# A change to a kernel

A Trainium2 kernel in raw Bass. Each change is traced through the code before it is run; then its result is given, and at the end why.

## The inputs

From the reference program:

~~~python
D_MODEL = 1024
BATCH = 1
SEQ = 512
DEPTH = 2
HEAD_DIM = 64
FOURIER_WIDTH = D_MODEL // 4
FOURIER_CH = HEAD_DIM
N_FOURIER_GROUPS = FOURIER_WIDTH // FOURIER_CH
ATTN_WIDTH = D_MODEL // 2
N_Q_HEADS = ATTN_WIDTH // HEAD_DIM
N_KV_HEADS = 2
KV_WIDTH = N_KV_HEADS * HEAD_DIM
MEM_WIDTH = D_MODEL // 4
N_MEM_HEADS = MEM_WIDTH // HEAD_DIM
N_MEM = 256
MIX_WIDTH = FOURIER_WIDTH + ATTN_WIDTH + MEM_WIDTH
IN_WIDTH = FOURIER_WIDTH + ATTN_WIDTH + 2 * KV_WIDTH + MEM_WIDTH
WINDOW = 128
BLOCK = 128
ROPE_THETA = 10000.0
D_FF = -(-8 * D_MODEL // (3 * 256)) * 256
EPS = 1e-6
NEG_INF = -1e30
D_FF_2 = 2816
NORM_EPS = 1e-6
LRU_WIDTH = 512
LRU_HEADS = 8
LRU_HEAD_DIM = LRU_WIDTH // LRU_HEADS
LRU_CONV_WIDTH = 4
LRU_C = 8.0
MLA_HEADS = 8
QK_NOPE_DIM = 64
QK_ROPE_DIM = 32
V_HEAD_DIM = 64
Q_LORA_RANK = 384
KV_LORA_RANK = 256
Q_BLOCK = 128
CONV_CH = 512
CONV_WIDTH = 31
N_BRANCH = 3
IN_A = 2 * LRU_WIDTH
IN_B = Q_LORA_RANK + KV_LORA_RANK + QK_ROPE_DIM
def setup_inputs(seed=0):
    out = dict(first_inputs(seed))
    for name, value in second_inputs(seed + 1).items():
        if name != "x":
            out[name + "_2"] = value
    return out
def setup_inputs(seed=0):
    import zlib
    import numpy as np
    out = dict(_drawn_inputs(seed))
    spreads = {}
    factors = {'sink': 8.0,
     'ffn1_norm_2': 8.0,
     'mix_norm_2': 4.463,
     'lru_conv_b_2': 2.886,
     'lru_b_gate_2': 25.369,
     'q_norm_2': 8.0,
     'kv_norm_2': 8.0,
     'conv_dw_b_2': 20.977,
     'conv_ln_g_2': 64.0,
     'conv_ln_b_2': 64.0,
     'conv_b_out_2': 47.665,
     'ffn2_norm_2': 8.0,
     'final_norm_2': 21.48,
     'b_in_2': 2.826}
    for name, (base, spread) in spreads.items():
        noise = np.random.default_rng([zlib.crc32(name.encode()), seed]).standard_normal(out[name].shape)
        drawn = base * np.exp(spread * noise) if base else spread * noise
        out[name] = __import__('jax').numpy.asarray(drawn.astype(out[name].dtype))
    for name, factor in factors.items():
        out[name] = (out[name] * factor).astype(out[name].dtype)
    return out
~~~

## The kernel

This version passes the check below. Parts that the changes do not touch are left out, as marked.

~~~python
from contextlib import ExitStack
import numpy as np
import concourse.bass as bass
from concourse import mybir
F32 = mybir.dt.float32
F32R = mybir.dt.float32r
I32 = mybir.dt.int32
ALU = mybir.AluOpType
ACT = mybir.ActivationFunctionType
P = 128
DEPTH = 2
SEQ = 512
D = 1024
DC = D // P
# ... lines 15 to 18 left out
HEAD = 64
WINDOW_HEADS = 8
# ... lines 21 to 23 left out
LC = LRU // P
# ... lines 25 to 27 left out
QK = 96
# ... lines 29 to 32 left out
IN_C = IN_B + Q_RANK + KV_RANK + PE_DIM
# ... lines 34 to 36 left out
MASKED = -1e30
UNIT = 16 * P
# ... lines 39 to 52 left out
    at, columns = 0, {}
    for name, rows in PARAM_ROWS:
# ... lines 55 to 58 left out
    at = -(-at // P) * P
# ... lines 60 to 78 left out
CONSTS = {}
def constants():
# ... lines 81 to 84 left out
        CONSTS[name] = (sum(p.shape[1] for p in parts), a.shape[1])
# ... lines 86 to 88 left out
    causal = np.where(i[None, :] <= i[:, None], 0.0, MASKED)
# ... lines 90 to 92 left out
    before = np.where(i[None, :] >= i[:, None], 0.0, MASKED)
# ... lines 94 to 112 left out
class Tally:
# ... lines 114 to 118 left out
        self.unit = self.split = self.group = 0
# ... lines 120 to 122 left out
    def one(self, name, by=1):
        self.n[name] = self.n.get(name, 0) + by
        return by
# ... lines 126 to 130 left out
    def next(self, name, by=1):
        self.one(name, by)
        return self.now(name)
    def turns(self, eng, first, end, per_turn, label):
        start = dict(self.n)
        eng.sem_inc(self.carrier, 1)
        with eng.Fori(first, end) as turn:
# ... lines 138 to 143 left out
            for name in set(self.n):
# ... lines 145 to 148 left out
                if made != per_turn.get(name, 0):
                    self.wrong.append((label, name, made, self.eng_name))
# ... lines 151 to 156 left out
SEVEN_ORDER = [(v - (name == "P3"), name) for v in range(N_SEVEN + 1)
               for name in ("P1", "P7", "P3", "P6", "P4", "P2", "P5")
# ... lines 159 to 164 stand in the diff
FF_FOURS = tuple(tuple(range(k, k + 4)) for k in range(0, FC - 2, 4))
FF_UNITS = (FF_FOURS + ((FC - 2, FC - 1),), ((FC - 2, FC - 1),) + FF_FOURS)
PER_TURN = {
    "ffn_in": {"lo_ready": 2, "raw_loaded0": 32, "raw_loaded1": 32},
    "ffn_out": {"hi_ready": 6, "lo_ready": 6, "piece_done": 6, "raw_loaded0": 96, "raw_loaded1": 96,
        "read_out0": 1, "read_out1": 1, "sq_ready": 4, "sq_used": 4},
    "w_out": {"hi_ready": 2, "lo_ready": 2, "piece_done": 2, "raw_loaded0": 32, "raw_loaded1": 32,
        "read_out0": 1, "read_out1": 1},
}
def two_blocks(nc, t, out):
    columns, n_param_tiles = param_columns()
    base = -(-nc.sbuf_base // 64) * 64
    top = [base]
    def place(name, shape, dt=F32, at=None):
        size = 4 * int(np.prod(shape[1:]))
        offset = top[0] if at is None else at
        if at is None:
            top[0] += -(-size // 32) * 32
        return nc.alloc_sbuf_tensor_at(name, shape, dt, offset=offset)
    KB = 1024
    ident = place("ident", [P, P])
    ones = place("ones", [P, P])
    rot_pe = place("rot_pe", [P, P])
    causal = place("causal", [P, SEQ])
    params = place("params", [P, n_param_tiles * P])
    freq = place("freq", [P, 2])
    stats = place("stats", [P, 4, 32])
    sinks = place("sinks", [P, DEPTH * WINDOW_HEADS])
# ... lines 193 to 202 left out
    cosT = place("cosT", [P, SEQ])
    sinT = place("sinT", [P, SEQ])
    X = place("X", [P, 4, SEQ])
    xT = place("xT", [P, DC, SEQ])
    raw = place("raw", [P, 2, UNIT])
    W_HI = top[0]
    w_hi = place("w_hi", [P, 2, UNIT], F32R)
    W_LO = top[0]
    w_lo = place("w_lo", [P, 2, UNIT], F32R)
# ... lines 212 to 215 left out
    REGION_A = top[0]
    a_hi = place("a_hi", [P, DC, SEQ], F32R)
# ... lines 218 to 224 stand in the diff
    h_hi = place("h_hi", [P, FC, SEQ], F32R)
    top[0] += LINE
    H_LO = top[0]
    h_lo = place("h_lo", [P, FC, SEQ], F32R)
    x_tok = place("x_tok", [P, TC, D], at=REGION_B)
# ... lines 230 to 233 left out
    late_hi = place("late_hi", [P, 3, 4 * HALF], F32R, at=REGION_A + 20 * KB + ODD)
    more_hi = place("more_hi", [P, 5, QUAD], F32R, at=REGION_A)
    more_lo = place("more_lo", [P, 5, QUAD], F32R, at=REGION_A + 10 * KB)
# ... lines 237 to 242 stand in the diff
    X_SUMS = {"B11": 1, "T3": 3, "T2": 5, "B12": 6, "T4": 7, "B21": 8, "T1": 9, "B22": 10}
    X_FORMS = {"B11": (seven_x[:, 0, :], seven_x[:, 1, :]), "T3": (seven_x[:, 2, :], seven_x[:, 3, :]),
# ... lines 245 to 247 left out
    A11, A12, A21, A22 = ((slice(0, 4), 0), (slice(4, 8), 0), (slice(0, 4), 1), (slice(4, 8), 1))
    def quarter(slot, which):
        return raw[:, slot, :].rearrange("p (k b n) -> p k b n", b=2, n=P)[:, which[0], which[1], :]
# ... lines 251 to 257 left out
        at = {"S1": 2 * slot, "S4": 2 * slot + 1, "A22": 4}[name]
# ... lines 259 to 263 left out
        at = ("S1", "S4").index(name)
# ... lines 265 to 283 left out
        at = b1[0]
        b1[0] += 4 * int(np.prod(shape[1:]))
        assert b1[0] <= top[0]
        return place(name, shape, dt, at=at)
# ... lines 288 to 305 left out
    angles = place("angles", [P, 4, SEQ], at=b1[0])
# ... lines 307 to 337 left out
    def window_quads(q, k, v):
        quads = []
        for kv in range(2):
            for b in range(TC):
                first, end = max(b - 1, 0), min(b + 2, TC)
                rows = []
# ... lines 344 to 352 left out
    def memory_quads(q, k, v):
        quads = []
        for pair in range(MEM_HEADS // 2):
            for c in range(2):
                rows = []
# ... lines 358 to 364 left out
    def mla_row(r):
        return slice(r * (r + 1) // 2 * P, (r + 1) * (r + 2) // 2 * P)
    stack = ExitStack()
    with stack:
        G = [stack.enter_context(nc.psum_tensor(f"products{i}", [P, 2, SEQ], F32)) for i in range(2)]
        B4, B5, B6, B7 = (stack.enter_context(nc.psum_tensor(f"small{i}", [P, SEQ], F32)) for i in range(4))
        sems = {}
        def sem(name):
            sems[name] = stack.enter_context(nc.semaphore(name))
            return sems[name]
        raw_loaded = [sem("raw_loaded0"), sem("raw_loaded1")]
        hi_ready = sem("hi_ready")
# ... lines 377 to 384 stand in the diff
        soft_in, soft_exp, setup_done = sem("soft_in"), sem("soft_exp"), sem("setup_done")
        sin_done = sem("sin_done")
        x_ready = sem("x_ready")
        src_ready = sem("src_ready")
        ah_ready, al_ready = sem("ah_ready"), sem("al_ready")
# ... lines 390 to 421 left out
        gain_loaded, tok_copied, x_added = sem("gain_loaded"), sem("tok_copied"), sem("x_added")
# ... lines 423 to 428 stand in the diff
            first, step = columns[name]
            return params[0:last, l * step + first + c:l * step + first + c + 1]
# ... lines 431 to 436 stand in the diff
        ahead_from = last_window - 2
# ... lines 438 to 489 left out
            return ap.unsqueeze(1).broadcast_to([ap.shape[0], n, ap.shape[-1]])
# ... lines 491 to 509 stand in the diff
                        raw[:, s, at:at + nk * n].rearrange("p (k n) -> p k n", n=n),
                        t[w][bass.ds(l, 1), row:row + nk * P, bass.ds(first, n)].rearrange("o (k p) n -> p (o k) n", p=P),
                    ).then_inc(raw_loaded[s], 16)
            def head_unit(w, l, first, heads, width, nk):
                s = c.unit % 2
                c.unit += 1
                sp.wait_ge(lo_ready, c.next("lo_ready"))
                src = t[w][l].rearrange("(k p) (h e) -> p k h e", p=P, e=width)
                at = 0
                for part in (slice(0, HEAD), slice(HEAD, width)):
                    n = heads * (part.stop - part.start)
                    for k in range(nk):
                        sp.dma_start(raw[:, s, at + k * n:at + (k + 1) * n].rearrange("p (h e) -> p h e", h=heads),
                                     src[:, k, first:first + heads, part]).then_inc(raw_loaded[s], 16)
# ... lines 524 to 532 left out
            def ffn(w1, w2, l, label):
                tall(w1, l, 0)
                tall(w1, l, FF)
                for i in c.turns(sp, 1, FF // (2 * P), PER_TURN["ffn_in"], "ffn_in"):
# ... lines 537 to 541 left out
                for i in c.turns(sp, 0, 2, PER_TURN["ffn_out"], "ffn_out"):
                    for j in range(2):
                        for row, nk in ((0, 8), (8, 8), (16, 6)):
                            tall(w2, l, i * (4 * P) + 2 * P * j, row=row * P, nk=nk)
# ... lines 546 to 551 stand in the diff
                for j in range(2):
                    tall("w_mem_kv", l, 2 * P * j)
                by_tokens("w_out", l, MIX_UNITS)
                ffn("w_ffn_in", "w_ffn_out", l, "one")
            for l in range(DEPTH):
                ffn("ffn1_w1_2", "ffn1_w2_2", l, "two")
                def conv_unit(j):
                    unit(("w_in_2", l, 0, DC, IN_C + P * j, P, 0), ("w_in_2", l, 0, DC, IN_C + LRU + P * j, P, UNIT // 2))
# ... lines 560 to 580 left out
                for i in c.turns(sp, 0, 2, PER_TURN["w_out"], "w_out"):
                    for j in range(2):
                        tall("w_out_2", l, i * (4 * P) + 2 * P * j)
                ffn("ffn2_w1_2", "ffn2_w2_2", l, "two" if l + 1 < DEPTH else "last")
            for t_ in range(TC):
                for half in range(2):
                    sp.wait_ge(final_ready, 2 * t_ + half + 1)
                    tokens, channels = slice(t_ * P, (t_ + 1) * P), slice(half * SEQ, (half + 1) * SEQ)
                    sp.dma_start(out[0, tokens, channels], out_tok[:, t_, channels]).then_inc(stored, 16)
            sp.wait_ge(stored, 2 * TC * 16)
# ... lines 591 to 597 stand in the diff
                pe.wait_ge(lo_ready, c.next("lo_ready"))
                c.unit += 1
            def fresh_chunk(banks, blocks, k, s, n):
                pe.wait_ge(ah_ready, c.next("ah_ready"))
                if k == 0:
                    pe.wait_ge(x_ready, c.now("x_ready") - DC + len(blocks))
                for b, (m, terms) in enumerate(blocks):
                    at, hi, _ = terms[k]
                    for q, w in enumerate((w_hi, w_lo)):
                        pe.matmul(banks[0:m, b, 0:n], w[:, s, at:at + m], hi, start=k == 0 and q == 0, stop=False)
                pe.wait_ge(al_ready, c.next("al_ready"))
# ... lines 609 to 611 left out
            def piece(blocks, first=True, last=True, n=SEQ, fresh=False, hooks=None, signals=True, into=0, ends=False,
# ... lines 613 to 615 left out
                if first:
                    pe.wait_ge(read_out[pair], c.next(f"read_out{pair}"))
# ... lines 618 to 639 left out
                if signals:
                    mm.then_inc(piece_done, 1)
# ... lines 642 to 646 left out
            def full(fresh=False, blocks=2, hi=a_hi, lo=a_lo, n=SEQ, hooks=None, **how):
                take_unit()
                tall(DC, blocks * P, hi, lo, blocks=blocks, fresh=fresh, n=n, hooks=hooks, **how)
            def by_tokens(hi, lo, halves, before, last_stage=False):
                p = c.group % 2
                scaled = c.now("y_scaled")
                for half, (banks, units) in enumerate(zip(token_banks(p), halves)):
                    if half and last_stage:
                        pe.wait_ge(tok_copied, 2 * TC)
                    for u, chunks in enumerate(units):
# ... lines 657 to 673 left out
                        if not last:
                            mm.then_inc(piece_done, 1)
# ... lines 676 to 714 left out
            def seven():
                at = {name: c.now(name) for name in SEVEN_TOTALS}
                halves = c.now("half_lo")
                first_unit, first_group = c.unit, c.group
# ... lines 719 to 887 left out
            def all_read_out():
                for p in range(2):
# ... lines 890 to 913 stand in the diff
                    else:
                        pe.wait_ge(swap_copied, c.next("swap_copied"))
                    for j in range(4):
                        mm = pe.transpose(B6[:, j * P:(j + 1) * P],
                                          mem_tok[:, j % 2, (2 * i + j // 2) * P:(2 * i + j // 2 + 1) * P], ident[:])
                    mm.then_inc(swap_ready, 1)
# ... lines 920 to 925 stand in the diff
                    pe.wait_ge(read_out[pair], c.now(f"read_out{pair}") + 1)
                def keys(j):
                    for bank, name in ((B4, f"dup{j}"), (B5, f"rot_k{j}")):
                        if j:
                            pe.wait_ge(rot_used, c.next("rot_used"))
                        pe.matmul(bank[:], c1[name][:], zkv[:, 0, :], start=True, stop=True).then_inc(rot_ready, 1)
# ... lines 932 to 937 stand in the diff
                    for j in range(TC):
                        mm = pe.transpose(B6[:, j * P:(j + 1) * P], zkv[:, 1, j * P:(j + 1) * P], ident[:])
# ... lines 940 to 953 left out
                def rotated_queries(first):
                    pe.wait_ge(read_out[spare], c.next(f"read_out{spare}"))
# ... lines 956 to 1002 left out
                def fill(i, part):
                    if i < 4:
                        fill_tile(a_hi, a_lo, i % 2, part)
                    elif i < 6:
                        if i == 4 and part == 0:
                            pe.wait_ge(al_ready, c.next("al_ready", DC))
# ... lines 1009 to 1239 left out
        def _(act):
            c = Tally("scalar")
            c.n.update(read_out0=1, read_out1=1, sq_used=1)
            def split_hi(loads=2):
                s = c.split % 2
                c.split += 1
                act.wait_ge(raw_loaded[s], c.next(f"raw_loaded{s}", 16 * loads))
                act.activation(w_hi[:, s, :], raw[:, s, :], ACT.Copy).then_inc(hi_ready, 1)
# ... lines 1248 to 1273 left out
            def highs_of_x(gain, l, fresh=True):
                for i in range(DC):
                    if fresh:
                        act.wait_ge(x_ready, c.next("x_ready"))
                    c.apart(act)
                    act.activation(a_hi[:, i, :], xT[:, i, :], ACT.Copy, scale=col(gain, l, i)).then_inc(ah_ready, 1)
# ... lines 1280 to 1304 left out
            def seven():
# ... lines 1306 to 1313 left out
                def high_aa(v):
# ... lines 1315 to 1319 left out
                    whole = raw[:, s, :].rearrange("p (k b n) -> p k b n", b=2, n=P)[:, :, 0, :]
# ... lines 1321 to 1362 left out
                for v in range(N_SEVEN + 2):
# ... lines 1364 to 1379 left out
                    if v == 0:
                        act.wait_ge(piece_done, c.next("piece_done"))
# ... lines 1382 to 1451 left out
            def last_tokens():
                act.dma_start(final_gain[:], t["final_norm_2"].partition_broadcast(P)).then_inc(gain_loaded, 16)
                for half, units in enumerate(FF_UNITS):
                    for u in range(len(units) - 1):
                        act.wait_ge(piece_done, c.next("piece_done"))
# ... lines 1457 to 1463 stand in the diff
                        act.wait_ge(tok_done, c.now("tok_done") + TC)
                        split_hi()
# ... lines 1466 to 1472 left out
            def latent_attention(leave, left):
# ... lines 1474 to 1482 left out
                def turned(half, n, last=False):
                    act.wait_ge(t_ready, c.next("t_ready"))
                    act.activation(mla_turned[half][:, 0:n], mla_turn_bank(2 * pair + half, last)[:, 0:n],
                                   ACT.Copy).then_inc(pt_ready, 1)
                exponentials(0, row_order)
                exponentials(1, row_order)
                for pair in range(MLA_HEADS // 2):
# ... lines 1490 to 1510 left out
                    turned(0, SEQ - P, before_last)
                    turned(1, SEQ - P, before_last)
# ... lines 1513 to 1515 left out
                leave()
# ... lines 1517 to 1547 stand in the diff
                group_skipped()
                for i in range(DC // 2):
                    act.wait_ge(swap_ready, c.next("swap_ready"))
                    act.activation(memT[:, 2 * i:2 * i + 2, :], B6[:], ACT.Copy).then_inc(swap_copied, 1)
                act.wait_ge(swap_copied, c.next("swap_copied", DC // 2))
                c.apart(act)
# ... lines 1554 to 1559 stand in the diff
                act.activation(v_tok[:], B6[:], ACT.Copy).then_inc(swap_copied, 1)
                act.wait_ge(four_ready, c.next("four_ready"))
                act.activation(mf[:], B6[:], ACT.Copy).then_inc(four_copied, 1)
                unit_done()
                group_skipped()
                c.one(f"read_out{c.group % 2}")
                group_skipped()
                def fourier_copy():
                    act.wait_ge(four_ready, c.next("four_ready"))
                    dst, src = ab[:, c.fouriers % TC, :], fill_bank
                    if c.fouriers >= TC:
                        dst = y_mix[:, c.fouriers - TC, :].rearrange("p (n two) -> p two n", two=2)
                        src = fill_bank.rearrange("p (two n) -> p two n", two=2)
                    act.activation(dst, src, ACT.Copy).then_inc(four_copied, 1)
                    c.fouriers += 1
                def turn_copy(n):
                    act.wait_ge(t_ready, c.next("t_ready"))
                    act.activation(turned_quad(n), turn_bank(n), ACT.Copy).then_inc(pt_ready, 1)
# ... lines 1578 to 1589 left out
                for i in range(len(quads) + 1):
# ... lines 1591 to 1593 left out
                    if i == 6:
                        act.wait_ge(swap_ready, c.next("swap_ready"))
                        act.activation(vm_tok[:], fill_bank, ACT.Copy).then_inc(swap_copied, 1)
# ... lines 1597 to 1620 left out
                for n, i in enumerate(mix_order):
# ... lines 1622 to 1626 left out
                    act.activation(a_hi[:, i, :], X[:, 2 + n % 2, :], ACT.Copy).then_inc(ah_ready, 1)
# ... lines 1628 to 1630 left out
            def positions():
                act.wait_ge(h_ready, c.now("h_ready"))
                c.apart(act)
                act.dma_start(X[:, 0, :].bitcast(I32), t["positions_2"][0].partition_broadcast(P)).then_inc(
# ... lines 1635 to 1638 left out
            for l in range(DEPTH):
                ffn("ffn1_norm", l, False, between=(positions, lambda: sine(sinT), lambda: sine(cosT), softplus), next_gain=("mix_norm", l), early=l > 0)
                def conv_gate(j):
                    group_read()
                    c.apart(act)
                    act.activation(X[:, 3, :], X[:, 3, :], ACT.Sigmoid, bias=col("b_c", l, LC + j)).then_inc(bias_done, 1)
# ... lines 1645 to 1647 left out
                for j in range(4):
# ... lines 1649 to 1651 left out
                    for b in range(2):
                        i = 2 * j + b
                        dst = lru_in[:, i, :] if j < 2 else gelu[:, i - LC, :]
                        act.activation(dst, X[:, 2 + b, :], ACT.Identity if j < 2 else ACT.Gelu_apprx_tanh,
                                       bias=col("b_a", l, i)).then_inc(bias_done, 1)
                for i in range(LC):
                    for j, name in enumerate(("b_r", "b_i")):
                        act.wait_ge(gates_ready, c.next("gates_ready"))
                        c.apart(act)
                        act.activation(sig[:, i, j, :], (B4, B5, B6, B7)[i % 2 * 2 + j][:], ACT.Sigmoid,
                                       bias=col(name, l, i)).then_inc(sig_ready, 1)
                c.one("sig_ready", 2 * LC)
                def lru_powers(i):
# ... lines 1665 to 1670 left out
                    act.activation(sig[:, i, 0, :], sig[:, i, 0, :], ACT.Exp, scale=once).then_inc(e2_ready, 1)
# ... lines 1672 to 1753 left out
                def left(chunks):
                    for chunk in chunks:
                        act.activation(a_hi[:, chunk, :], xT[:, chunk, :], ACT.Copy,
                                       scale=col("mix_norm", l, chunk)).then_inc(ah_ready, 1)
# ... lines 1758 to 1782 left out
                for j in range(0, DC // 2, 2):
                    for half in range(2):
                        unit_done()
                        gate(2 * half, (2 * (j + half) + 2 * DC, 2 * (j + half) + 1 + 2 * DC))
                        if j == 0 and half == 0:
                            for i in range(LC):
                                act.wait_ge(ln_ready, c.next("ln_ready"))
                                c.apart(act)
                                act.activation(conv[:, i, :], conv[:, i, :], ACT.Silu, bias=col("ln_b", l, i),
                                               scale=col("ln_g", l, i)).then_inc(act_step, c.one("act_step"))
# ... lines 1793 to 1805 left out
        def _(dve):
# ... lines 1807 to 1811 left out
            def split_lo(loads=2):
                s = c.split % 2
                c.split += 1
                c.one(f"raw_loaded{s}", 16 * loads)
                dve.wait_ge(hi_ready, c.next("hi_ready"))
                dve.tensor_tensor(w_lo[:, s, :], raw[:, s, :], w_hi[:, s, :].bitcast(F32), ALU.subtract).then_inc(lo_ready, 1)
# ... lines 1818 to 1942 left out
            def last_tokens(scale):
                first, second = token_banks(c.group % 2)
                def add(i, half):
                    dst = out_tok[:, i, half * SEQ:(half + 1) * SEQ]
# ... lines 1947 to 1952 left out
                def apply(i):
                    dve.wait_ge(pow_done, c.next("pow_done"))
                    for half in range(2):
                        channels = slice(half * SEQ, (half + 1) * SEQ)
# ... lines 1957 to 1982 left out
            def seven(gain, l):
# ... lines 1984 to 2022 left out
                def low_aa(v):
                    s = (c.split - 1) % 2
                    hi, lo = w_forms("AA", v, s)
                    whole = raw[:, s, :].rearrange("p (k b n) -> p k b n", b=2, n=P)[:, :, 0, :]
# ... lines 2027 to 2192 left out
            def latent_attention(leave, beside, gap, first_other, rest_of_other, last_queries):
# ... lines 2194 to 2207 left out
                def scale(h):
# ... lines 2209 to 2255 left out
            def rope_table(quarter, tile=X):
                two_pi = 2 * np.pi
                c1_, rest = 6.28125, two_pi - 6.28125
                c2_ = float(np.round(rest * 2 ** 19) / 2 ** 19)
                c3_ = float(np.round((rest - c2_) * 2 ** 30) / 2 ** 30)
                c4_ = float(rest - c2_ - c3_)
                stepped(dve.tensor_scalar(tile[:, 2, :], tile[:, 1, :], 1.0 / two_pi, quarter, ALU.mult, ALU.add))
                settled()
                stepped(dve.tensor_scalar(tile[:, 2, :], tile[:, 2, :], 1.5 * 2.0 ** 23, None, ALU.add))
                settled()
                stepped(dve.tensor_scalar(tile[:, 2, :], tile[:, 2, :], -1.5 * 2.0 ** 23, None, ALU.add))
                settled()
                src = tile[:, 1, :]
                for part in (c1_, c2_, c3_, c4_):
                    stepped(dve.scalar_tensor_tensor(tile[:, 3, :], tile[:, 2, :], -part, src, ALU.mult, ALU.add))
                    settled()
                    src = tile[:, 3, :]
                if quarter:
                    stepped(dve.tensor_scalar(tile[:, 3, :], tile[:, 3, :], float(np.pi / 2), None, ALU.add))
                    settled()
                dve.tensor_scalar(tile[:, 3, :], tile[:, 3, :], 3.1415925, -3.1415925, ALU.min, ALU.max).then_inc(angle, c.one("angle"))
# ... lines 2277 to 2307 left out
            def first_table():
                rope_angles(1)
                rope_table(0.0)
                dve.wait_ge(sin_done, c.next("sin_done"))
            def second_table():
                rope_table(0.25)
                dve.wait_ge(sin_done, c.next("sin_done"))
            dve.wait_ge(pool_step, 2)
            dve.memset(rows[:], 0.0).then_inc(rows_zeroed, 1)
# ... lines 2317 to 2356 stand in the diff
                    dve.wait_ge(rope_ready, c.now("rope_ready"))
                    dve.wait_ge(rot_ready, c.next("rot_ready", 2))
                    dve.tensor_tensor(kT[:, j, :], B4[:], cosT[:], ALU.mult).then_inc(rot_used, c.one("rot_used"))
                    dve.tensor_tensor(X[:, 2, :], B5[:], sinT[:], ALU.mult).then_inc(rot_used, c.one("rot_used"))
                    dve.wait_ge(rot_used, c.now("rot_used"))
                    dve.tensor_tensor(kT[:, j, :], kT[:, j, :], X[:, 2, :], ALU.add).then_inc(rope_ready, c.one("rope_ready"))
                def queries(banks, first, done, between=None):
# ... lines 2364 to 2373 left out
                    dve.wait_ge(read_out[done], c.now(f"read_out{done}"))
# ... lines 2375 to 2382 left out
                dve.tensor_scalar(mean_sq[:, 0:MEM // P], B7[:, 0:MEM // P], 1.0 / D, EPS, ALU.mult, ALU.add).then_inc(pow_asked, 1)
# ... lines 2384 to 2395 left out
                dve.tensor_copy(rs_b[:, 0:MEM], B7[:, 0:MEM]).then_inc(spread_read, 1)
# ... lines 2397 to 2399 left out
                def fill_evict(n):
                    dve.wait_ge(fill_done, c.next("fill_done"))
                    dst = (zfT[:, 0, :], zfT[:, 1, :], zmT[:, 0, :], zmT[:, 1, :],
                           kmT[:, 0, :], kmT[:, 1, :], vmT[:, 0, :], vmT[:, 1, :])[n]
                    width, scales = (SEQ, rs) if n < 4 else (MEM, rs_b)
                    dve.tensor_tensor(dst, fill_bank[:, 0:width], scales[:, 0:width], ALU.mult).then_inc(
# ... lines 2406 to 2525 left out
            for l in range(DEPTH):
# ... lines 2527 to 2721 left out
                def beside(pair):
# ... lines 2723 to 2733 left out
                for j in range(DC // 2):
# ... lines 2735 to 2743 left out
                    for b in range(2):
# ... lines 2745 to 2750 left out
                        dve.wait_ge(read_out[p], c.now(f"read_out{p}"))
# ... lines 2752 to 2759 left out
                for j in range(0, DC // 2, 2):
                    for half in range(2):
# ... lines 2762 to 2765 left out
                        if j == 0 and half == 0:
# ... lines 2767 to 2769 left out
                            for i in range(LC):
                                dve.tensor_tensor(conv[:, i, :], conv[:, i, :], B6[:], ALU.mult).then_inc(ln_ready, c.one("ln_ready"))
                            for i in range(LC):
                                low_of(yc_lo[:, i, :], conv[:, i, :], yc_hi[:, i, :], "branch_ready")
                    for half in range(2):
# ... lines 2775 to 2785 left out
                        dve.wait_ge(read_out[p], c.now(f"read_out{p}"))
# ... lines 2787 to 2793 left out
                for j in range(4):
# ... lines 2795 to 2799 left out
                    dve.wait_ge(read_out[p], c.now(f"read_out{p}"))
# ... lines 2801 to 2804 left out
        def _(pool):
# ... lines 2806 to 2820 left out
                pool.dma_start(x_sum("T3"), x_sum("B22"), accum_op=ALU.add).then_inc(t3_landed, 16)
# ... lines 2822 to 2829 stand in the diff
                pool.dma_start(mem_tok[:], t["mem"].rearrange("o (t p) d -> p (o t) d", p=P)).then_inc(mem_loaded, 16)
                inverse_roots(TC)
                for name, tile in c1.items():
                    at, n = CONSTS[name]
                    pool.dma_start(tile[:], t["consts"][:, at:at + n]).then_inc(c1_loaded, 16)
# ... lines 2835 to 2852 left out
            for l in range(DEPTH):
                inverse_roots(TC)
                token_sums()
                pool.wait_ge(piece_done, c.next("piece_done", 16))
# ... lines 2857 to 2876 left out
def row_copies(t, rows, columns):
    whole = {"g_pre_mix": "g_pre_mix", "g_mem": "g_mem", "g_grp": "g_grp", "g_post_mix": "g_post_mix",
# ... lines 2879 to 2885 left out
    for name, n in counts.items():
        first, step = columns[name]
# ... lines 2888 to 2900 stand in the diff
            dst = rows[at % P:at % P + n, at // P, :]
            if name in biases:
                src = t["b_in_2"][l, biases[name]:biases[name] + n * P].rearrange("(c p) -> c p", p=P)
            elif name == "b_kpe":
                dst = dst[:, 0:QK]
                src = t["b_in_2"][l:l + 1, IN_C - QK:IN_C]
            elif name in ("b_r", "b_i"):
                half = HEAD * (name == "b_i")
                dst = dst.rearrange("c (t e) -> c t e", t=2)
                src = t["lru_b_gate_2"][l, :, half:half + HEAD].rearrange("(c t) e -> c t e", t=2)
# ... lines 2911 to 2917 stand in the diff
        "positions_2", "ffn1_norm_2", "ffn1_w1_2", "ffn1_w2_2", "mix_norm_2", "w_in_2", "b_in_2", "lru_conv_w_2",
        "lru_conv_b_2", "lru_w_gate_2", "lru_b_gate_2", "lru_lambda_2", "lru_w_out_2", "q_norm_2", "w_uq_2",
        "kv_norm_2", "w_ukv_2", "mla_w_o_2", "conv_dw_w_2", "conv_dw_b_2", "conv_ln_g_2", "conv_ln_b_2",
        "conv_w_out_2", "conv_b_out_2", "w_out_2", "ffn2_norm_2", "ffn2_w1_2", "ffn2_w2_2", "final_norm_2"]
# ... lines 2922 to 2936 left out
~~~

## The check

Each version is built for the chip and then run in the instruction-level simulator with its race detector on. The run must end, and the outputs must be finite and agree with the reference within bounds. A version can fail by a data race, a semaphore race, a deadlock, NaN or inf, wrong values, a read of memory that it has not written, or a refusal by the build. The simulator fills memory that was never written with NaN and refuses most reads of bytes that still belong to an earlier tile. The race detector takes semaphore waits and drains, with what follows from them, as order. Queue order serves between TensorE's matmuls and transposes, except in the row-tile case below; on another engine it does not order a compute instruction's write after an earlier compute instruction's read, whatever the distance. It also counts as data races, when nothing orders them, two engines on one PSUM bank and 32-partition quadrant, reads included; two matmuls from different row tiles of one tiling mode into one bank and quadrant; and two Pool instructions in which different Q7 cores both read or both write the same 16 partitions, the cores being counted from each operand's start partition. A wait on an engine's compute instruction covers its earlier compute instructions. Most reads of SBUF or PSUM bytes last written under another tensor's name are refused, padding included.

## Change 1, to the kernel above

~~~diff
--- before.py
+++ after.py
@@ -159,6 +159,7 @@
                if (v < N_SEVEN or name == "P3") and (v or name != "P3")]
 SEVEN_AT = {key: n + 1 for n, key in enumerate(SEVEN_ORDER)}
 N_PRODUCTS = len(SEVEN_ORDER)
+FIRST_CHUNKS = 4
 COPY_AT = {key: n + 1 for n, key in enumerate(key for key in SEVEN_ORDER if key[1] not in ("P4", "P2"))}
 LAST_USE = ("P1", "P1", "P7", "P7", "P6", "P6", "P4", "P4", "P2", "P5", "P3")
 MIX_UNITS = (((2, 3, 4, 5), (0, 1, 6, 7)), ((2, 3, 4, 5), (0, 1, 6, 7)))
@@ -218,7 +219,6 @@
     a_lo = place("a_lo", [P, DC, SEQ], F32R)
     dft = place("dft", [P, TC // 2, 2, SEQ], at=REGION_A)
     ab = place("ab", [P, TC, SEQ], at=REGION_A + 16 * KB)
-    rows = place("rows", [P, n_param_tiles, P], at=REGION_A)
     out_tok = place("out_tok", [P, TC, D], at=REGION_A)
     top[0] += LINE
     REGION_B = top[0]
@@ -237,6 +237,7 @@
     early_hi = place("early_hi", [P, 3, QUAD], F32R, at=H_LO + 32 * KB)
     early_lo = place("early_lo", [P, 3, QUAD], F32R, at=H_LO + 38 * KB)
     more_sums = place("more_sums", [P, 5, QUAD], at=REGION_A + 10 * KB)
+    rows = place("rows", [P, n_param_tiles, P], at=H_LO + 38 * KB)
     early_sums = place("early_sums", [P, 3, QUAD], at=H_LO + 38 * KB)
     x_sums = place("x_sums", [P, 11, 4 * HALF], at=REGION_B + ODD)
     h_full = place("h_full", [P, FC, SEQ], at=H_LO)
@@ -377,8 +378,9 @@
         lo_ready = sem("lo_ready")
         piece_done = sem("piece_done")
         read_out = [sem("read_out0"), sem("read_out1")]
-        consts_loaded, x_loaded, rows_zeroed = sem("consts_loaded"), sem("x_loaded"), sem("rows_zeroed")
-        ident_loaded, x_rest_loaded = sem("ident_loaded"), sem("x_rest_loaded")
+        consts_loaded, rows_zeroed = sem("consts_loaded"), sem("rows_zeroed")
+        x_loaded = [sem(f"x_loaded{i}") for i in range(DC // 2)]
+        ident_loaded, other_rows_loaded, xt_first = sem("ident_loaded"), sem("other_rows_loaded"), sem("xt_first")
         rows_loaded, pos_loaded, turned = sem("rows_loaded"), sem("pos_loaded"), sem("turned")
         turn_copied, angle, table = sem("turn_copied"), sem("angle"), sem("table")
         xt_copied = sem("xt_copied")
@@ -423,6 +425,8 @@
         final_ready, stored = sem("final_ready"), sem("stored")
         Tally.carrier = sem("wait_carrier")
         row_loads = row_copies(t, rows, columns)
+        first_rows = [(dst, src) for tile, dst, src in row_loads if tile == 0]
+        other_rows = [(dst, src) for tile, dst, src in row_loads if tile]
         n_setup_loads = 3
         block = stack.enter_context(nc.Block())
         def col(name, l, c, last=P):
@@ -431,6 +435,7 @@
         row_order = (3, 2, 1, 0)
         score_banks = [B4[:], B5[:], B6[:], B7[:]]
         fill_bank, out_bank = G[0][:, 0, :], G[0][:, 1, :]
+        first_columns = G[1][:, 0, 0:P]
         window = window_quads(qT, kT, v_tok)
         quads = window + memory_quads(zmT, kmT, vm_tok)
         last_window = len(window)
@@ -491,19 +496,20 @@
         @block.sync
         def _(sp):
             c = Tally("sync")
-            for half in range(2):
-                channels = slice(half * SEQ, (half + 1) * SEQ)
+            for i in range(DC // 2):
+                channels = slice(2 * P * i, 2 * P * (i + 1))
                 sp.dma_start(x_tok[:, :, channels],
-                             t["x"].rearrange("o (t p) d -> p (o t) d", p=P)[:, :, channels]).then_inc(
-                                 (x_loaded, x_rest_loaded)[half], 16)
-            sp.wait_ge(rows_zeroed, 1)
-            for dst, src in row_loads[1::2]:
-                sp.dma_start(dst, src).then_inc(rows_loaded, 16)
+                             t["x"].rearrange("o (t p) d -> p (o t) d", p=P)[:, :, channels]).then_inc(x_loaded[i], 16)
+            def rows_of_parameters():
+                sp.wait_ge(rows_zeroed, 1)
+                for dst, src in other_rows:
+                    sp.dma_start(dst, src).then_inc(other_rows_loaded, 16)
             def unit(*parts):
                 s = c.unit % 2
                 c.unit += 1
                 assert len(parts) == 2
-                sp.wait_ge(lo_ready, c.next("lo_ready"))
+                if c.unit > 2:
+                    sp.wait_ge(lo_ready, c.next("lo_ready"))
                 c.apart(sp)
                 for w, l, row, nk, first, n, at in parts:
                     sp.dma_start(
@@ -546,6 +552,8 @@
             for l in range(DEPTH):
                 tall("w_in", l, 6 * P)
                 tall("w_in", l, 2 * P)
+                if l == 0:
+                    rows_of_parameters()
                 tall("w_in", l, 4 * P)
                 tall("w_in", l, 0)
                 tall("w_in", l, 8 * P)
@@ -591,7 +599,6 @@
         @block.tensor
         def _(pe):
             c = Tally("tensor")
-            c.n["lo_ready"] = 2
             c.n["sq_used"] = 1
             c.n["x_ready"] = DC
             def take_unit():
@@ -890,24 +897,52 @@
                     pe.wait_ge(read_out[p], c.now(f"read_out{p}") + 1)
             pe.wait_ge(ident_loaded, 16)
             for i in range(DC):
-                if i % (DC // 2) == 0:
-                    pe.wait_ge((x_loaded, x_rest_loaded)[i // (DC // 2)], 16)
-                if i >= 2:
-                    pe.wait_ge(xt_copied, i - 1)
+                if i % 2 == 0:
+                    pe.wait_ge(x_loaded[i // 2], 16)
+                if i >= FIRST_CHUNKS:
+                    pe.wait_ge(xt_first, i - FIRST_CHUNKS + 1)
                 for tc in range(TC):
-                    mm = pe.transpose((B4, B5)[i % 2][:, tc * P:(tc + 1) * P], x_tok[:, tc, i * P:(i + 1) * P], ident[:])
+                    mm = pe.transpose((B4, B5, B6, B7)[i % 4][:, tc * P:(tc + 1) * P], x_tok[:, tc, i * P:(i + 1) * P],
+                                      ident[:])
                 mm.then_inc(turned, 1)
-            pe.wait_ge(rows_loaded, c.next("rows_loaded", 16 * len(row_loads)))
-            for i in range(n_param_tiles):
-                if i < 2:
-                    pe.wait_ge(xt_copied, DC - 1 + i)
+                if i == FIRST_CHUNKS - 1:
+                    pe.wait_ge(rows_loaded, 16 * len(first_rows))
+                    pe.transpose(first_columns, rows[:, 0, :], ident[:]).then_inc(turned, 1)
+            def first_unit():
+                pair = c.group % 2
+                c.group += 1
+                s = c.unit % 2
+                pe.wait_ge(read_out[pair], c.next(f"read_out{pair}"))
+                pe.wait_ge(hi_ready, 1)
+                for k in range(DC):
+                    pe.wait_ge(ah_ready, c.next("ah_ready"))
+                    for b in range(2):
+                        at = k * (2 * P) + b * P
+                        pe.matmul(G[pair][:, b, :], w_hi[:, s, at:at + P], a_hi[:, k, :], start=k == 0, stop=False)
+                for k in range(DC):
+                    pe.wait_ge(al_ready, c.next("al_ready"))
+                    for b in range(2):
+                        at = k * (2 * P) + b * P
+                        pe.matmul(G[pair][:, b, :], w_hi[:, s, at:at + P], a_lo[:, k, :], start=False, stop=False)
+                take_unit()
+                for k in range(DC):
+                    for b in range(2):
+                        at = k * (2 * P) + b * P
+                        mm = pe.matmul(G[pair][:, b, :], w_lo[:, s, at:at + P], a_hi[:, k, :], start=False, stop=k == DC - 1)
+                mm.then_inc(piece_done, 1)
+                pe.wait_ge(turn_copied, 1)
+                pe.wait_ge(consts_loaded, c.next("consts_loaded", 16 * n_setup_loads))
+            def other_parameters():
+                pe.wait_ge(other_rows_loaded, 16 * len(other_rows))
+                pe.wait_ge(xt_copied, 1)
+                for i in range(1, n_param_tiles):
+                    mm = pe.transpose(B4[:, (i - 1) * P:i * P], rows[:, i, :], ident[:])
+                mm.then_inc(turned, 1)
+            for l in range(DEPTH):
+                if l == 0:
+                    first_unit()
                 else:
-                    pe.wait_ge(turn_copied, i - 1)
-                pe.transpose((B4, B5)[i % 2][:, 0:P], rows[:, i, :], ident[:]).then_inc(turned, 1)
-            for l in range(DEPTH):
-                full(fresh=True)
-                if l == 0:
-                    pe.wait_ge(consts_loaded, c.next("consts_loaded", 16 * n_setup_loads))
+                    full(fresh=True)
                 def memory_tile(i):
                     if i == 0:
                         pe.wait_ge(mem_loaded, c.next("mem_loaded", 16))
@@ -920,6 +955,8 @@
                 beside = sums_beside()
                 beside.update({(0, 7): lambda: memory_tile(0), (1, 2): lambda: memory_tile(1),
                                (1, 4): lambda: memory_tile(2), (1, 6): lambda: memory_tile(3)})
+                if l == 0:
+                    beside[0, 4] = other_parameters
                 full(hooks=beside)
                 c.one("swap_copied")
                 def evicted(pair):
@@ -932,6 +969,7 @@
                 first_pair = c.group % 2
                 def first_keys():
                     pe.wait_ge(c1_loaded, c.next("c1_loaded", 16 * len(c1)))
+                    pe.wait_ge(turn_copied, 2)
                     pe.wait_ge(read_out[first_pair], c.now(f"read_out{first_pair}"))
                     keys(0)
                     pe.wait_ge(swap_copied, c.now("swap_copied"))
@@ -1457,7 +1495,7 @@
                         if not half or u < len(units) - 2:
                             split_hi()
                         for m in {1: range(4), 3: range(4, 2 * TC)}.get(u, ()) if not half else ():
-                            act.wait_ge(turned, n_param_tiles + DC + 1 + m)
+                            act.wait_ge(turned, 2 + DC + 1 + m)
                             act.activation(out_tok[:, m // 2, m % 2 * SEQ:(m % 2 + 1) * SEQ], (B4, B5, B6, B7)[m % 4][:],
                                            ACT.Copy).then_inc(tok_copied, 1)
                     if not half:
@@ -1517,31 +1555,39 @@
             def constant(tile, name, loaded):
                 at, n = CONSTS[name]
                 act.dma_start(tile[:], t["consts"][:, at:at + n]).then_inc(loaded, 16)
-            constant(ident, "ident", ident_loaded)
             act.dma_start(angles[:, 0, :].bitcast(I32), t["positions"][0].partition_broadcast(P)).then_inc(
                 pos_loaded, c.one("pos_loaded", 16))
             constant(freq, "freq", pos_loaded)
             c.one("pos_loaded", 16)
+            constant(ident, "ident", ident_loaded)
             act.wait_ge(rows_zeroed, 1)
-            for dst, src in row_loads[0::2]:
+            for dst, src in first_rows:
                 act.dma_start(dst, src).then_inc(rows_loaded, 16)
-            constant(rot_pe, "rot_pe", consts_loaded)
-            constant(causal, "causal", consts_loaded)
-            act.dma_start(sinks[:], t["sink"].rearrange("l h -> (l h)").partition_broadcast(P)).then_inc(consts_loaded, 16)
             def sine(table, tile=X):
                 act.wait_ge(angle, c.next("angle"))
                 act.activation(table[:], tile[:, 3, :], ACT.Sin).then_inc(sin_done, c.one("sin_done"))
-            for i in range(n_param_tiles):
-                act.wait_ge(turned, DC + i + 1)
-                act.activation(params[:, i * P:(i + 1) * P], (B4, B5)[i % 2][:, 0:P], ACT.Copy).then_inc(turn_copied, 1)
-            split_hi()
+            for i in range(FIRST_CHUNKS):
+                act.wait_ge(turned, i + 1)
+                act.activation(xT[:, i, :], (B4, B5, B6, B7)[i][:], ACT.Copy).then_inc(xt_first, 1)
+            act.wait_ge(turned, FIRST_CHUNKS + 1)
+            act.activation(params[:, 0:P], first_columns, ACT.Copy).then_inc(turn_copied, 1)
+            act.wait_ge(turn_copied, 1)
+            for i in range(DC):
+                if i == FIRST_CHUNKS:
+                    split_hi()
+                if i < FIRST_CHUNKS:
+                    act.wait_ge(xt_first, i + 1)
+                else:
+                    act.wait_ge(xt_copied, i - FIRST_CHUNKS + 1)
+                act.activation(a_hi[:, i, :], xT[:, i, :], ACT.Copy, scale=col("g_pre_mix", 0, i)).then_inc(ah_ready, 1)
+            c.one("x_ready", DC)
             for l in range(DEPTH):
                 if l == 0:
-                    highs_of_x("g_pre_mix", l)
                     split_hi()
                     squares_of_x()
                     sine(sinT, angles)
-                    sine(cosT, angles)
+                    act.wait_ge(turned, DC + 2)
+                    act.activation(params[:, P:n_param_tiles * P], B4[:, 0:(n_param_tiles - 1) * P], ACT.Copy).then_inc(turn_copied, 1)
                 else:
                     operand("g_pre_mix", l)
                 unit_done()
@@ -1554,6 +1600,8 @@
                 for i in range(DC):
                     act.activation(m_hi[:, i, :], memT[:, i, :], ACT.Copy, scale=col("g_mem", l, i)).then_inc(ah_ready, 1)
                     square(memT[:, i, :], MEM)
+                if l == 0:
+                    sine(cosT, angles)
                 unit_done()
                 group_skipped()
                 act.wait_ge(swap_ready, c.next("swap_ready"))
@@ -2317,40 +2365,39 @@
             dve.memset(ones[:], 1.0).then_inc(sq_used, c.one("sq_used"))
             dve.memset(tiny[:, 0, :], 0.0).then_inc(read_out[0], c.one("read_out0"))
             dve.memset(tiny[:, 4, :], 0.0).then_inc(read_out[1], c.one("read_out1"))
-            for s in range(2):
-                dve.memset(raw[:, s, :], 0.0).then_inc(lo_ready, 1)
-            for i in range(DC):
-                dve.wait_ge(turned, i + 1)
-                dve.tensor_copy(xT[:, i, :], (B4, B5)[i % 2][:]).then_inc(xt_copied, 1)
             rope_angles(0, 2, angles)
             rope_table(0.0, angles)
-            dve.wait_ge(xt_copied, DC)
-            dve.wait_ge(turn_copied, n_param_tiles)
+            for i in range(FIRST_CHUNKS, DC):
+                dve.wait_ge(turned, i + 2)
+                dve.tensor_copy(xT[:, i, :], (B4, B5, B6, B7)[i % 4][:]).then_inc(xt_copied, 1)
+            dve.wait_ge(xt_first, FIRST_CHUNKS)
+            dve.wait_ge(xt_copied, DC - FIRST_CHUNKS)
             dve.memset(tiny[:, 1, :], 0.0).then_inc(x_ready, c.one("x_ready", DC))
-            split_lo()
             for l in range(DEPTH):
                 if l == 0:
                     for i in range(DC):
                         lows_of_x(i, "g_pre_mix", l)
                     split_lo()
+                    split_lo()
                     dve.wait_ge(consts_loaded, c.next("consts_loaded", 16 * n_setup_loads))
                     stepped(dve.tensor_scalar(minus_sinks[:], sinks[:], -1.0, None, ALU.mult))
                 begin_sum()
                 operand()
-                if l == 0:
-                    dve.wait_ge(sin_done, c.next("sin_done"))
-                    rope_table(0.25, angles)
-                    dve.wait_ge(sin_done, c.next("sin_done"))
                 piece()
                 split_lo()
                 inverse_rms(rs, D)
                 scaled(zkv[:], group(), rs)
+                if l == 0:
+                    dve.wait_ge(sin_done, c.next("sin_done"))
+                    rope_table(0.25, angles)
                 begin_sum()
                 for i in range(DC):
                     dve.wait_ge(ah_ready, c.next("ah_ready"))
                     dve.scalar_tensor_tensor(m_lo[:, i, :], memT[:, i, :], col("g_mem", l, i), m_hi[:, i, :].bitcast(F32),
                                              ALU.mult, ALU.subtract).then_inc(al_ready, c.one("al_ready"))
                     add_square(MEM)
+                if l == 0:
+                    dve.wait_ge(sin_done, c.next("sin_done"))
                 piece()
                 scaled(qT[:, 0:2, :], group(), rs)
                 def keys(j):
@@ -2822,8 +2869,10 @@
             pool.memset(minus_half[:], -0.5).then_inc(pool_step, 1)
             pool.memset(mean_sq[:], 1.0).then_inc(pool_step, 1)
             pool.wait_ge(pool_step, 2)
-            pool.wait_ge(x_loaded, 16)
-            pool.wait_ge(x_rest_loaded, 16)
+            for name, tile in (("rot_pe", rot_pe), ("causal", causal)):
+                at, n = CONSTS[name]
+                pool.dma_start(tile[:], t["consts"][:, at:at + n]).then_inc(consts_loaded, 16)
+            pool.dma_start(sinks[:], t["sink"].rearrange("l h -> (l h)").partition_broadcast(P)).then_inc(consts_loaded, 16)
             for l in range(DEPTH):
                 pool.wait_ge(x_ready, c.next("x_ready", DC))
                 c.apart(pool)
@@ -2888,13 +2937,13 @@
         if name != "dw_w":
             dst = rows[first % P:first % P + DEPTH * n, first // P, :]
         if name in whole:
-            out.append((dst, t[whole[name]].rearrange("l (c p) -> (l c) p", p=P)))
+            out.append((first // P, dst, t[whole[name]].rearrange("l (c p) -> (l c) p", p=P)))
             continue
         if name == "conv4_w":
-            out.append((dst, t["lru_conv_w_2"].rearrange("l k (c p) -> (l k c) p", p=P)))
+            out.append((first // P, dst, t["lru_conv_w_2"].rearrange("l k (c p) -> (l k c) p", p=P)))
             continue
         if name == "final_norm":
-            out.append((dst, t["final_norm_2"].rearrange("(c p) -> c p", p=P)))
+            out.append((first // P, dst, t["final_norm_2"].rearrange("(c p) -> c p", p=P)))
             continue
         for l in range(DEPTH):
             at = first + l * step
@@ -2911,7 +2960,7 @@
             else:
                 assert name == "dw_w"
                 src = t["conv_dw_w_2"][l].rearrange("k (c p) -> (k c) p", p=P)
-            out.append((dst, src))
+            out.append((at // P, dst, src))
     return out
 _INS = ["x", "mem", "positions", "w_in", "w_fourier", "w_mem_kv", "w_out", "w_ffn_in", "w_ffn_out", "sink",
         "g_pre_mix", "g_mem", "g_grp", "g_post_mix", "g_pre_ffn", "g_post_ffn",
~~~

### Trace

1. Hunks in order.
 - `FIRST_CHUNKS = 4` is added. `rows` moves from REGION_A to `H_LO + 38 * KB`.
 - Semaphores: `x_loaded` becomes four; `x_rest_loaded` goes; `other_rows_loaded` and `xt_first` arrive.
 - `row_loads` is split by tile; `first_columns = G[1][:, 0, 0:P]`.
 - sync: four x loads, no `lo_ready` wait for two units, other rows after the second unit.
 - tensor: `lo_ready` start value 2 is removed; transposes use B4 to B7; `first_unit` and `other_parameters` are new; a hook goes at (0, 4); `first_keys` waits `turn_copied` 2.
 - scalar: DMAs reordered, four chunk copies, parameters in two copies, `a_hi` loop inline, cosine later, `turned` base `2 + DC`.
 - vector: raw memsets removed, copies of chunks 4 to 7, both `split_lo` calls in the loop, cosine table later.
 - Pool: three constant DMAs; two x waits removed. `row_copies` yields triples.

2. Do the `lo_ready` counts agree without the two memsets? In the old code units 1, 2, 3 waited 1, 2, 3, of which 2 came from memsets. Now `if c.unit > 2` (after the increment) makes unit 3 wait 1, which is the first `split_lo`, the reader of slot 0. Unit 4 waits 2. PE's `take_unit` waits 1 for the first unit, matching the removed `c.n["lo_ready"] = 2`. The sums are shifted alike on both engines.

3. Is any part of `raw` read unwritten now? The first two units are `tall("w_in", l, 6 * P)` and `2 * P`, each 8 chunks by 256 columns = 2048 = UNIT floats. Both slots are filled entirely before `split_hi`, which waits `raw_loaded` 32. Later partial units find old data under the same name.

4. Transposes. Chunks 0 to 3 go to B4 to B7 with `turned` 1 to 4; the first columns make 5. Chunk 4 needs `xt_first` 1, chunk 7 needs 4, so ACT has read each bank before PE rewrites it. DVE waits `i + 2`: chunk 4 waits 6, chunk 7 waits 9. Those are exactly the increments. Chunk 4 in B4 is made after tile 0's transpose, and that one goes to G[1], another bank. ACT reads G[1] while PE writes B4 or B5 and DVE reads another bank: no shared bank.

5. Is `x_tok` complete? Chunk i waits `x_loaded[i // 2]` on even i; each DMA covers 256 channels, two chunks. Each semaphore has one DMA and full count 16.

6. ACT's `a_hi` loop. Chunks below 4 wait `xt_first` i + 1, its own copies; chunk 4 waits `xt_copied` 1, chunk 7 waits 4. The gain needs tile 0: `act.wait_ge(turn_copied, 1)` covers it, provided `g_pre_mix` lies in tile 0; `PARAM_ROWS` is left out. The former loop called `c.apart(act)` between wait and scaled activation; this one does not. The body of `apart` is left out. Passing code also has waits directly before pointer operands, as in the `m_lo` instruction, so the omission shows no broken order on its own.

7. DVE's lows. Before them DVE waits `xt_first` 4 and `xt_copied` 4, and sets `x_ready` to 8. ACT books `c.one("x_ready", DC)` in place of its eight waits; tallies agree. The parameter bytes reach DVE through `ah_ready`, a later ACT instruction than the tile 0 copy.

8. `first_unit`. Group 0 uses G[0]; `read_out0` is 1 from the memset. It waits `hi_ready` 1; ACT makes that at i = 4 of its loop. PE takes `ah_ready` 1 to 8, `al_ready` 1 to 8, then `lo_ready` 1. DVE does eight lows, then `split_lo`. There is no cycle: lows depend only on ACT. Terms are w_hi·a_hi, w_hi·a_lo, w_lo·a_hi; `start=k == 0` once per bank, each block its own bank, `stop` on the last. One `piece_done` follows. `turn_copied` 1 is awaited before the second unit reuses G[1].

9. Does ACT's `turned` 10 deadlock? PE increments it in the (0, 4) hook of the second unit. That needs `lo_ready` 2, hence ACT's second `split_hi`, which stands before the wait; squares and the first sine are also before it. `other_rows_loaded` comes from sync right after unit 2 with only `rows_zeroed` awaited. Unit 3 is behind those DMAs and needs just `lo_ready` 1. Nothing PE needs by that hook lies behind ACT's wait in the printed lines.

10. Does `beside[0, 4] =` overwrite a hook of `sums_beside`? Its keys are left out, so this stays unresolved. The tiles at (0, 7), (1, 2), (1, 4), (1, 6) are untouched.

11. B4 in `other_parameters`: four 128-column slots exist, so up to five tiles fit; the count is left out. DVE's only use of B4 was chunk 4, awaited by `xt_copied` 1. ACT's read of chunk 0 is covered by `xt_first`. The next printed B4 writer is `keys(0)`, behind `turn_copied` 2. B6 and B7 are free earlier, since `al_ready` implies DVE's copies.

12. `rows` bytes: at five tiles 2560 per partition, 38 KB to 40.5 KB within `h_lo`'s 44 KB; `x_tok` is the first 16 KB of REGION_B. The whole tile is zeroed under its own name, then loaded after `rows_zeroed`. Could `angles` or a `b1` tensor lie there? `angles` is at `b1[0]`, whose value is left out; no printed overlap.

13. Another reader of the parameters on ACT: `g_mem` is read after `act.wait_ge(swap_copied, ...)`, increments made after the second parameter copy, so it is covered whichever tile it lies in. PE and DVE receive later ACT signals.

14. Cosine. DVE waits `sin_done` 1 before `rope_table(0.25, angles)` rewrites columns 2 and 3, then does the `m_lo` loop, then waits 2. ACT does `m_hi`, then `sine(cosT)` on `angle` 2, which DVE signalled before its loop. No cycle forms, and `keys` reads `cosT` after the second wait.

15. Pool. Its three DMAs give `consts_loaded` 48 = 16·3, as PE and DVE wait. The x waits removed from Pool are implied by `x_ready` 8, set after all transposes were copied, before `mem_tok` is loaded. `turned` ends setup at 8 + 2 = 10, and `2 + DC + 1 + m` starts at 11.

16. Weighing. No printed line gives a fault. The riskiest new access is PE's write of B4 from the hook, with its copy by ACT; `pe.wait_ge(xt_copied, 1)` and `pe.wait_ge(turn_copied, 2)` close it. What remains open is left-out layout around `rows` and the hook keys. The forecast is a pass, with the place of `rows` as the chief doubt.

Verdict before the run: it passes the check (chance of passing: 70 in 100).

### Result

The version passed the check. It also gave the right result on a Trainium2 chip.

## Why change 1 passed

A near version failed with a data race:

~~~text
RaceCondition: Single-core race (core 0)
WRITE(a_hi_77) without proper synchronization with prior op WRITE(rows_81) that updates other_rows_loaded to 16, but this WRITE only waited on other_rows_loaded >= 0. The prior op is SDMA packets on HWDGE queue of SP (qSPDynamicHW) engines 0,1,2,3,4,5,6,7 (#8 on engine 0).
Prior Instruction I-160 :  SP DMACopy wait:S[rows_zeroed]>=1 out=[dt.float32@rows_81_set+128:[[640, 8], [1, 128]]] in=[dt.float32@in_b_in_2_set:[[128, 8], [1, 128]]] queue=qSPDynamicHW mode=Copy oob_is_err=True cce_op=AluOpType.bypass single_packet=False ant_dge_precooked=True  update:S[other_rows_loaded]+=16
[cut]
~~~

From that version to this one:

~~~diff
--- before.py
+++ after.py
@@ -220,5 +220,4 @@
     dft = place("dft", [P, TC // 2, 2, SEQ], at=REGION_A)
     ab = place("ab", [P, TC, SEQ], at=REGION_A + 16 * KB)
-    rows = place("rows", [P, n_param_tiles, P], at=REGION_A)
     out_tok = place("out_tok", [P, TC, D], at=REGION_A)
     top[0] += LINE
@@ -239,4 +238,5 @@
     early_lo = place("early_lo", [P, 3, QUAD], F32R, at=H_LO + 38 * KB)
     more_sums = place("more_sums", [P, 5, QUAD], at=REGION_A + 10 * KB)
+    rows = place("rows", [P, n_param_tiles, P], at=H_LO + 38 * KB)
     early_sums = place("early_sums", [P, 3, QUAD], at=H_LO + 38 * KB)
     x_sums = place("x_sums", [P, 11, 4 * HALF], at=REGION_B + ODD)
~~~

The easiest place to break is the early start of `a_hi`. ACT now writes it once tile 0 is in: it waits for `turned` and `turn_copied` 1, but not for `other_rows_loaded`. Meanwhile sync's DMAs still fill the remaining tiles of `rows`, and PE reads them only at the (0, 4) hook of the second unit. So `rows` must not share bytes with `a_hi`.

The line that ensures this is `rows = place("rows", [P, n_param_tiles, P], at=H_LO + 38 * KB)`. The message's row step of 640 means five tiles, or 2560 bytes, ending at 40.5 KB of `h_lo`'s 44 KB.

The near version differs only in leaving `rows` at `REGION_A`, where `a_hi` begins. The message names the pair: DMA I-160 writing `rows_81` and a write of `a_hi_77` that waited on `other_rows_loaded >= 0`. I-160's offset 128 is tile 1, bytes 512 to 1023, inside `a_hi[:, 0, :]`. The later write is therefore likely ACT's first Copy; its id is cut.

Before the change the shared place was safe: PE waited for all `row_loads`, and ACT copied every parameter tile before `highs_of_x`. The deciding rule, that only waits, drains and what follows from them order a compute instruction's access after a DMA's, comes from the check. The Trainium skill, in "DMA: Bandwidth & Descriptors", agrees that only the full completion count shows that data has landed.

The trace in hindsight. Steps 9 and 12 came nearest: 9 shows ACT running ahead of the other rows, 12 places `rows` inside `h_lo`. Neither says that `REGION_A` is `a_hi`'s start, so the reason for the move was missed; step 16 ranked the B4 write first and left `rows` as a doubt.

Step 4 is false in "PE writes B4 or B5": all four `xt_first` increments precede ACT's read of `first_columns`, so PE may be in B6 or B7 too. Its conclusion stands, since G[1] is another bank.

The tile count left open in step 11 is five, so four tiles fill B4 exactly. Steps 6, 7, 10 and 12 leaned on left-out lines; the pass shows no fault from `apart`, the hook keys or `angles` in the simulated run.

To carry over. When a staging tile's load is split so that part of it lands after compute has begun, list every tile that shares its bytes and check that each early writer waits for the late part and for the instructions that read it, or that the tile has moved.
